# A change to a kernel

A Trainium2 kernel in Tile. Each change is traced through the code before it is run; then its result is given, and at the end why.

## The inputs

From the reference program:

~~~python
D_MODEL = 1024
BATCH = 1
SEQ = 512
DEPTH = 1
CHUNK = 64
Q_BLOCK = 128
MEM_LEN = 256
HEAD_DIM = 64
BR_W = 512
N_BRANCH = 4
A_HEADS = BR_W // (2 * HEAD_DIM)
F_HEADS = BR_W // HEAD_DIM
CONV_W = BR_W
CONV_K = 31
SC_W = BR_W
SC_K = 3
IN_COLS = 3 * BR_W + (3 * BR_W + F_HEADS) + 2 * CONV_W + 3 * SC_W
X_HEADS = 4
X_HEAD_DIM = 128
X_W = X_HEADS * X_HEAD_DIM
D_FF = 2816
FFN_K = 3
EPS = 1e-6
kernel_name = "hybrid_parallel_gated_streaming_encoder"
_drawn_inputs = setup_inputs
def setup_inputs(seed: int = 0) -> dict:
    key = jax.random.key(seed)
    ks = iter(jax.random.split(key, 48))
    L, D = DEPTH, D_MODEL
    def nrm(shape, scale):
        return jax.random.normal(next(ks), shape, jnp.float32) * scale
    def gain(shape):
        return 1.0 + nrm(shape, 0.05)
    return {
        "x": nrm((BATCH, SEQ, D), 1.0),
        "mem": nrm((BATCH, MEM_LEN, D), 1.0),
        "norm_mix_pre": gain((L, D)),
        "norm_mix_post": gain((L, D)),
        "w_in": nrm((L, D, IN_COLS), D ** -0.5),
        "b_fgt": 2.0 + nrm((L, F_HEADS), 0.1),
        "lam_q1": nrm((L, HEAD_DIM), 0.1),
        "lam_k1": nrm((L, HEAD_DIM), 0.1),
        "lam_q2": nrm((L, HEAD_DIM), 0.1),
        "lam_k2": nrm((L, HEAD_DIM), 0.1),
        "diff_norm": gain((L, 2 * HEAD_DIM)),
        "b_glu": nrm((L, 2 * CONV_W), 0.02),
        "conv_dw": nrm((L, CONV_K, CONV_W), CONV_K ** -0.5),
        "conv_dw_b": nrm((L, CONV_W), 0.02),
        "conv_ln_g": gain((L, CONV_W)),
        "conv_ln_b": nrm((L, CONV_W), 0.02),
        "sc_w": nrm((L, SC_K, SC_W), SC_K ** -0.5),
        "w_branch": nrm((L, N_BRANCH, BR_W, D), BR_W ** -0.5),
        "w_gate": nrm((L, D, N_BRANCH * D), D ** -0.5),
        "b_gate": nrm((L, N_BRANCH * D), 0.02),
        "w_out": nrm((L, D, D), D ** -0.5),
        "norm_x_pre": gain((L, D)),
        "norm_x_post": gain((L, D)),
        "norm_mem": gain((L, D)),
        "w_xq": nrm((L, D, X_W), D ** -0.5),
        "w_xkv": nrm((L, D, 2 * X_W), D ** -0.5),
        "w_xo": nrm((L, X_W, D), X_W ** -0.5),
        "norm_ffn_pre": gain((L, D)),
        "norm_ffn_post": gain((L, D)),
        "w_up": nrm((L, D, 2 * D_FF), D ** -0.5),
        "ffn_dw": nrm((L, FFN_K, 2 * D_FF), FFN_K ** -0.5),
        "ffn_dw_b": nrm((L, 2 * D_FF), 0.02),
        "w_down": nrm((L, D_FF, D), D_FF ** -0.5),
    }
def setup_inputs(seed=0):
    import zlib
    import numpy as np
    out = dict(_drawn_inputs(seed))
    spreads = {}
    factors = {'b_fgt': 40.664,
     'lam_q1': 200.0,
     'lam_k2': 200.0,
     'b_glu': 7.569,
     'conv_dw_b': 4.499,
     'conv_ln_g': 2.99,
     'conv_ln_b': 8.0,
     'b_gate': 8.0,
     'ffn_dw_b': 4.171,
     'diff_norm': 3.879,
     'lam_k1': 8.0}
    for name, (base, spread) in spreads.items():
        noise = np.random.default_rng([zlib.crc32(name.encode()), seed]).standard_normal(out[name].shape)
        drawn = base * np.exp(spread * noise) if base else spread * noise
        out[name] = __import__('jax').numpy.asarray(drawn.astype(out[name].dtype))
    for name, factor in factors.items():
        out[name] = (out[name] * factor).astype(out[name].dtype)
    return out
~~~

## The kernel

This version passes the check below. Parts that the changes do not touch are left out, as marked.

~~~python
import math
from collections import deque
from contextlib import ExitStack
from types import SimpleNamespace
import concourse.bass as bass
import concourse.tile as tile
from concourse import mybir
from concourse._compat import with_exitstack
F32 = mybir.dt.float32
F32R = mybir.dt.float32r
AF = mybir.ActivationFunctionType
ALU = mybir.AluOpType
AX = mybir.AxisListType
PSUM = bass.MemoryType.PSUM
DRAM = bass.MemoryType.DRAM
P = 128
S = 512
D = 1024
NT = S // P
NK = D // P
BR = 512
HD = 64
MEM = 256
DFF = 2816
NF = DFF // P
EPS = 1e-6
WB = 2 * 520
LINE = 256
HALF_SHIFT = 16
BIG = -float(2.0 ** 100)
LAMBDA_INIT = 0.8 - 0.6 * math.exp(-0.3 * 0)
O_AQ, O_AK, O_AV, O_FQ, O_FK, O_FV, O_FG = 0, 512, 1024, 1536, 2048, 2560, 3072
O_CA, O_CG, O_SX, O_SB, O_SC = 3080, 3592, 4104, 4616, 5128
class Background:
    def __init__(self, rate, width):
        self.queue, self.rate, self.width = [], rate, width
        self.clock = self.last = self.credit = 0.0
    def add(self, gen, name):
        self.queue.append([name, gen, 0.0])
    def step(self, task):
        try:
            cost, wait = next(task[1])
        except StopIteration:
            self.queue.remove(task)
            return 0.0
        task[2] = self.clock + wait
        return cost
    def tick(self):
        self.credit = min(self.credit + (self.clock - self.last) * self.rate, 4.0)
        self.last = self.clock
# ... lines 51 to 58 stand in the diff
def hybrid_layer(ctx: ExitStack, tc: tile.TileContext, a: dict, out: bass.AP):
    nc = tc.nc
    V, A, G, PE, SP = nc.vector, nc.scalar, nc.gpsimd, nc.tensor, nc.sync
    gp = ctx.enter_context(tc.tile_pool(name="g", bufs=1))
    psum = ctx.enter_context(tc.tile_pool(name="ps", bufs=4, space=PSUM))
    dram = ctx.enter_context(tc.tile_pool(name="dr", bufs=1, space=DRAM))
    turn_of = SimpleNamespace(n=0, shared=True)
    def bank(tag=None):
        if tag is None:
            turn_of.n += 1
            tag = "av" if turn_of.shared and turn_of.n % 2 else "mm"
        return psum.tile([P, 512], F32, tag=tag, name=f"ps_{tag}", bufs=2)
    def share(shared):
        return None, None, lambda: vars(turn_of).update(n=1, shared=shared)
    x_d, mem_d = a["x"][0], a["mem"][0]
    w_in, w_gate, w_out = a["w_in"][0], a["w_gate"][0], a["w_out"][0]
    w_branch, w_xq, w_xkv, w_xo = a["w_branch"][0], a["w_xq"][0], a["w_xkv"][0], a["w_xo"][0]
    w_up, w_down = a["w_up"][0], a["w_down"][0]
    ident = gp.tile([P, P], F32, name="ident")
    G.memset(ident, 0.0)
    G.affine_select(out=ident, in_=ident, pattern=[[-1, P]], compare_op=ALU.not_equal, fill=1.0,
                    base=0, channel_multiplier=1)
    nhalf = gp.tile([P, 8], F32, name="nhalf")
    G.memset(nhalf[:, :4], -0.5)
    G.memset(nhalf[:, 4:], EPS)
    eps = nhalf[:, 4:]
    small = {n: gp.tile([P, k], F32, name=n) for n, k in (("lam", 1), ("bfg", 8), ("s_dn", 1))}
    ht_tiles = [gp.tile([P, NK, S], F32R, tag=n, name=n) for n in ("hth", "htl")]
    w_tiles, w_used = {}, {"wh": 0, "wl": 0}
    def space(pool, name, n):
        if n:
            pool.tile([P, n // 4], F32, name=name)
    for i in range(8):
        n = ("wh", "wl")[i % 2]
        w_tiles[n, i // 2] = gp.tile([P, WB], F32R, tag=f"{n}{i // 2}", name=n)
        if i == 0:
            small.update((n, gp.tile([P, k], F32, name=n)) for n, k in (("s_b_gate", 32), ("s_b_glu", 8), ("s_ln_g", 4)))
        elif i < 6:
            n = ("fz_raw", "fz", "fe", "fu", "fd")[i - 1]
            small[n] = gp.tile([P, NT * 8], F32, name=n)
            space(gp, f"gap{i}", -4 * WB % LINE - 128)
        elif i == 6:
            space(gp, f"gap{i}", -4 * WB % LINE)
    small.update((n, gp.tile([P, k], F32, name=n)) for n, k in (("cq", NT * 8), ("s_ln_b", 4)))
    space(gp, "gap7", 160)
    def weights_tile(kind):
# ... lines 105 to 107 left out
    def split(ps, hi, lo, scale=None):
# ... lines 109 to 116 left out
    def load_raw(src, shape, order=same, more=False):
        n = int(math.prod(shape[1:]))
        if more:
# ... lines 120 to 123 left out
            ns.xr.append(raw)
        else:
            raw = gp.tile([P, WB], F32, tag="wr", name="wr", bufs=2)
# ... lines 127 to 144 left out
    bg = Background(0.7, 2)
    def run_blocks(jobs, ahead=3):
        jobs = iter(jobs)
        pending = []
        def fetch():
            while True:
# ... lines 151 to 153 left out
                if job[1] is None:
                    pending.append((job[0]() if callable(job[0]) else job[0] or (), job[2]))
                else:
                    pending.append((load_weights(*job[:2], *job[3:]), job[2]))
# ... lines 158 to 161 left out
        while pending:
# ... lines 163 to 166 left out
            bg.tick()
    def matmul(ps, lhs, rhs, start, stop):
        PE.matmul(ps, lhs, rhs, start=start, stop=stop)
        bg.clock += max(int(math.prod(rhs.shape[1:])), 256) * 0.00042
    def transpose(ps, x, n=P):
        PE.transpose(ps, x, ident[:n, :n])
        bg.clock += 0.107
# ... lines 174 to 177 left out
    def channel_major(ps, w, act, sl=slice(0, S)):
        hi, lo = w
        nk = hi.shape[1]
        for k in range(nk):
            mm3(ps[:, sl], hi[:, k, :], lo[:, k, :], act[0][:, k, sl], act[1][:, k, sl], k == 0, k == nk - 1)
            if k == 3 < nk - 1:
                bg.tick()
# ... lines 185 to 200 left out
    def normed(pool, x_t, gain, y_t, ends=None):
# ... lines 202 to 207 left out
        if ends is not None:
            ends.append(end.ins)
        return y_t
    def to_channels(y_t, act, t):
        sl = slice(t * P, (t + 1) * P)
        for half in range(2):
            ps = bank("tr")
# ... lines 215 to 221 left out
        return (gp.tile([P, NK, S], F32R, tag="hth", name="hth"),
                gp.tile([P, NK, S], F32R, tag="htl", name="htl"))
    ht = new_ht()
    tc.swap_default_side()
    m1 = tc.tile_pool(name="m1", bufs=1)
    m1p = m1.__enter__()
# ... lines 228 to 232 left out
    def e4(dtype=F32):
        return m1p.tile([P, 2, S], dtype, tag="e", name="e", bufs=3)
# ... lines 235 to 241 left out
    gain_row = m1p.tile([P, D], F32, tag="pth", name="gain_row", bufs=2)
    keep(G.memset(gain_row[:, 512:], 0.0))
    ones = m1p.tile([P, P], F32, tag="fbias", name="ones", bufs=2)
# ... lines 245 to 249 left out
    space(m1p, "gap10", 64)
    xs = m1p.tile([P, NT, D], F32, tag="v", name="xs")
    space(m1p, "gap11", LINE - 64)
# ... lines 253 to 257 left out
    G.memset(mask_a[0:HD, S - HD:S], BIG)
# ... lines 259 to 261 left out
    for t in range(2, NT):
# ... lines 263 to 277 left out
    for i, plan in enumerate(plans):
        r_t = m1p.tile([P, P], F32, tag="fbias" if i == 2 else "ck", name=f"rows{i}", bufs=2)
# ... lines 280 to 284 left out
        rows.append((r_t, n))
    gain = [bank("sc"), bank("sc")]
    glu = [bank("mm") for _ in range(2)]
# ... lines 288 to 294 left out
    for t in range(2):
        y_t = m1p.tile([P, D], F32, tag="ptl", name="nt", bufs=2)
        parts = [m1p.tile([P, 1], F32, tag=f"st_s{i}", name=f"st_s{i}", bufs=2) for i in range(2)]
# ... lines 298 to 300 left out
        y01.append(y_t)
        parts01.append(parts)
    for _ in range(3):
        busy(256)
    for t in range(2):
        r01.append(rstd_of(m1p, parts01[t]))
    wa = [m1p.tile([P, 6 * S], F32R, tag="qk", name="wa", bufs=2)[:, HALF_SHIFT:HALF_SHIFT + 4 * S].rearrange(
        "p (a b) -> p a b", a=4) for _ in range(2)]
    space(m1p, "gap12", 32)
# ... lines 310 to 318 left out
    def turn(t, half):
        ps = turned[t, half] = bank("av" if half else "tr")
# ... lines 321 to 366 left out
    w_g = [split_weights(*raw, V, lambda ins: casts.append(keep(ins)), HALF_SHIFT) for raw in raw_g]
    glu.extend(bank("av") for _ in range(2))
    for i in range(2):
        for p in range(3):
            first_half(i, p, w_g[i], glu[2:])
            if p == 2 - 2 * i:
                with tc.issue_after(casts[-1].ins):
                    y_t = normed(m1p, xs[:, 2 + i], gain, m1p.tile([P, D], F32, tag="ptl", name="nt", bufs=2))
# ... lines 375 to 378 left out
    def to_columns():
        for i, (r_t, n) in enumerate(rows):
            ps = bank("tr")
# ... lines 382 to 384 left out
            par.append(t)
    def scaled(name, n, factor):
        t = small[f"s_{name}"]
# ... lines 388 to 397 left out
    lam, bfg = small["lam"], small["bfg"]
    class Sums:
        def __init__(self, w, pairs, tile, queue, name):
            self.w, self.tile, self.queue, self.held = w, tile, queue, {}
            self.pairs, self.dram = pairs, dram.tile([pairs * P, 2 * D], F32, name=name)
        def load(self, q):
            if q < self.pairs:
                self.held[q] = [self.tile() for _ in range(2)]
                for i, x in enumerate(self.held[q]):
                    self.queue.dma_start(x, self.w[(2 * q + i) * P:(2 * q + i + 1) * P, :])
        def add(self, q):
            (b11, b12), (b21, b22) = ((x[:, :S], x[:, S:]) for x in self.held[q])
            V.tensor_tensor(b22, b22, b12, ALU.subtract)
            V.tensor_tensor(b12, b12, b11, ALU.subtract)
            V.tensor_tensor(b11, b22, b11, ALU.add)
            V.tensor_tensor(b21, b21, b11, ALU.subtract)
        def store(self, q):
            for i, x in enumerate(self.held.pop(q)):
                self.queue.dma_start(self.dram[q * P:(q + 1) * P, i * D:(i + 1) * D], x)
# ... lines 417 to 433 left out
    def seven_banks(phase):
        names = (("M2", "sc"), ("M3", "tr"), ("M4", "mm")) if phase else (("M1", "sc"), ("M6", "tr"), ("M5", "mm"),
                                                                         ("M7", "av"))
        return {name: [bank(tag) for _ in range(2)] for name, tag in names}
# ... lines 438 to 443 left out
    def taps(dst, src, w, n):
        for k in range(n - 1):
            s = n - 1 - k
            ins = V.scalar_tensor_tensor(dst[:, s:], src[:, :S - s], w(k), dst[:, s:], ALU.mult, ALU.add)
        return ins
    conv_u, conv_y = y8(F32), y8(F32)
    def c_jobs():
        st = {}
        def done(j, part, ps):
            if part == 0:
                st[j] = e4()
                A.activation(st[j][:, 0], ps, AF.Identity, bias=half["glu"][:, j:j + 1], scale=0.5)
                return
            e = st.pop(j)
            A.activation(e[:, 1], ps, AF.Tanh, bias=half["glu"][:, 4 + j:5 + j], scale=0.5)
            V.scalar_tensor_tensor(conv_u[:, j], e[:, 1], 1.0, e[:, 0], ALU.add, ALU.mult)
            bg.add(conv_task(j), "conv")
        def body_second(hi, lo):
            finish_init()
            for j in range(2):
                for part in range(2):
# ... lines 465 to 472 left out
                    done(j, part, ps)
        yield w_g[0], None, body_second
        for j in range(2, 4):
            for part in range(2):
                def body(hi, lo, j=j, part=part):
                    ps = bank()
                    channel_major(ps, (hi, lo), ht)
                    done(j, part, ps)
                yield *cols(w_in, (O_CG if part else O_CA) + j * P), body, V, keep if j == 2 else same
    def lam_task():
        keep(G.dma_start(bfg, a["b_fgt"][0].partition_broadcast(P)))
        e = e4()
        vec = e[:, 0, :6 * HD].rearrange("p (i c) -> p i c", i=6)
# ... lines 486 to 496 left out
    def conv_task(j):
        n = 31
        dst, src = conv_y[:, j], conv_u[:, j]
        with tc.issue_after(conv_ends[j - 2]) if j > 1 else ExitStack():
            V.tensor_scalar(dst, src, pc("conv_dw", 30 * 4 + j), pc("conv_b", j), ALU.mult, ALU.add)
        yield 0.5, 0.0
        for k in range(n - 1):
            s = n - 1 - k
            ins = V.scalar_tensor_tensor(dst[:, s:], src[:, :S - s], pc("conv_dw", k * 4 + j), dst[:, s:],
                                         ALU.mult, ALU.add)
            if k == n - 2:
                conv_ends.append(ins.ins)
            yield 0.66, 0.0
    def squares(dst, src, n):
        V.transpose(dst.rearrange("p (b n c) -> p n b c", b=4, c=32), src.rearrange("p (n b c) -> p n b c", b=4, c=32))
    def turn(dst, src, n, between, name, blocks_first=False):
# ... lines 513 to 521 left out
        for b in range(4):
            G.dma_start(dst[b * 32:b * 32 + 32].rearrange("r (i x) -> r i x", i=4), form[b])
        yield 0.0, 5.0
    def conv_norm_task():
        xn = m1p.tile([P, 5, S], F32, tag="qk", name="xn", bufs=2)
        tok, chan = (dram.tile([P, NT * S], F32, name=n) for n in ("conv_tok", "conv_chan"))
        yield 0.0, 2.0
        while len(conv_ends) < 4:
            yield 0.0, 0.5
        sq = conv_u.rearrange("p j c -> p (j c)").rearrange("p (b t j c) -> p j t b c", b=4, t=NT, j=4)
        for j in range(4):
            V.transpose(sq[:, j], conv_y[:, j].rearrange("p (t b c) -> p t b c", t=NT, b=4))
# ... lines 534 to 540 left out
        tokens = xn[:, :4].rearrange("p a (t x) -> p t a x", t=NT)
        sq = conv_y.rearrange("p j c -> p (j c)").rearrange("p (a j t c) -> p t a j c", a=4, j=4, t=NT)
        for t in range(NT):
            st = m1p.tile([P, 6], F32, tag="bn6", name="bn6", bufs=2)
            mv = m1p.tile([P, 2], F32, tag="bn2", name="bn2", bufs=2)
            V.bn_stats(st, tokens[:, t])
            V.bn_aggr(mv, st)
            r = rstd_of(m1p, [mv[:, 1:2]])
            V.tensor_scalar(tokens[:, t], tokens[:, t], mv[:, 0:1], r, ALU.subtract, ALU.mult)
            yield 1.5, 0.0
        for t in range(NT):
# ... lines 552 to 559 left out
        turned_y = xn[:, :4].rearrange("p b (j t c) -> p j t b c", j=4, t=NT)
        while "d" in y:
# ... lines 562 to 564 left out
        for j in range(4):
            e = e4()
            one, two = (e[:, i].rearrange("p (t b c) -> p t b c", t=NT, b=4) for i in range(2))
            A.activation(one, turned_y[:, j], AF.Identity, bias=pc("ln_b", j), scale=pc("ln_g", j))
            A.activation(two, turned_y[:, j], AF.Tanh, bias=half["ln_b"][:, j:j + 1], scale=half["ln_g"][:, j:j + 1])
            V.scalar_tensor_tensor(e[:, 0], e[:, 1], 1.0, e[:, 0], ALU.add, ALU.mult)
            split(e[:, 0], y["c"][0][:, j], y["c"][1][:, j], 0.5)
            yield 1.4, 1.0
    def d_jobs():
        y["d"] = (y8b(), y8b())
        for j in range(4):
            st = {}
            def body_x(hi, lo, st=st):
                ps = bank()
                channel_major(ps, (hi, lo), ht)
                st["e"] = e4()
                A.copy(st["e"][:, 0], ps)
            def body_c(hi, lo, j=j, st=st):
                ps = bank()
                channel_major(ps, (hi, lo), ht)
                e = st["e"]
                V.tensor_tensor(e[:, 0], ps, e[:, 0], ALU.mult)
                V.tensor_scalar(e[:, 1], e[:, 0], pc("sc_w", 8 + j), None, ALU.mult)
                taps(e[:, 1], e[:, 0], lambda k: pc("sc_w", k * 4 + j), 3)
            def body_b(hi, lo, j=j, st=st):
                ps = bank()
                channel_major(ps, (hi, lo), ht)
                e = st["e"]
                V.tensor_tensor(e[:, 1], ps, e[:, 1], ALU.mult)
                split(e[:, 1], y["d"][0][:, j], y["d"][1][:, j])
            yield *cols(w_in, O_SX + j * P), body_x
            yield *cols(w_in, O_SC + j * P), body_c
            yield *cols(w_in, O_SB + j * P), body_b
    def v_jobs(c0, dst):
        st = {}
        for kb in range(4):
            def body(hi, lo, kb=kb):
                if kb == 0:
                    st["ps"] = [bank() for _ in range(NT)]
                if kb == 3:
                    v = m1p.tile([P, 2, NT, BR], F32R, tag="v", name="v")
                    dst.append((v[:, 0], v[:, 1]))
                for t in range(NT):
                    sl = slice(t * P, (t + 1) * P)
                    for k in range(2):
                        kk = kb * 2 + k
                        mm3(st["ps"][t], ht[0][:, kk, sl], ht[1][:, kk, sl], hi[:, k], lo[:, k],
                            kk == 0, kk == NK - 1)
                    if kb == 3:
# ... lines 614 to 627 stand in the diff
                low = V.tensor_tensor(qk[rows[1 - c], c], ps[r], qk[r, c].bitcast(F32), ALU.subtract)
# ... lines 629 to 635 stand in the diff
                A.copy(qk[rows[1 - c], 2 + c], ps[r])
                V.tensor_tensor(qk[r, 4 + c], ps[r], qk[r, 2 + c].bitcast(F32), ALU.subtract)
            then(qk)
        yield *cols(w_in, cq + j * P), body_q
        yield *cols(w_in, ck + j * P), body_k
    def scores(ps, qk, c, q0, w):
        q = slice(q0, q0 + P)
        matmul(ps[:, :w], qk[:, c, q], qk[:, 2 + c, :w], True, False)
        matmul(ps[:, :w], qk[:, c, q], qk[:, 4 + c, :w], False, True)
    def to_keys_major(e, n, pt_h, pt_l, local):
        ps = bank("tr")
        for kt in range(n):
            transpose(ps[:, kt * P:(kt + 1) * P], e[:, kt * P:(kt + 1) * P])
        sl = slice(local * P, (local + 1) * P)
        split(ps[:, :n * P].rearrange("p (k c) -> p k c", k=n), pt_h[:, :n, sl], pt_l[:, :n, sl])
    def values(ps, terms, pt, half):
        n = 2 * half + 2
        for kt in range(n):
            q0 = P if kt == n - 1 else 0
            passes = terms(kt)
            for i, (v, p) in enumerate(passes):
                matmul(ps[:, half * 256 + q0:half * 256 + 256], v, pt[p][:, kt, q0:256],
                       kt == 0 and i == 0, kt == n - 1 and i == len(passes) - 1)
    def pt_tiles():
        return (m1p.tile([P, 4, 256], F32R, tag="pth", name="pth", bufs=2),
# ... lines 661 to 666 stand in the diff
            if step in (3, 5):
                if av is None:
                    av = bank("av")
                vh, vl = (x[:, :, h * P:(h + 1) * P] for x in v[0])
                values(av, lambda kt: ((vh[:, kt], 0), (vh[:, kt], 1), (vl[:, kt], 0)), pt, step // 2 - 1)
            cost = 0.0
            if 1 <= step <= 4:
                if step in (1, 3):
                    pt = pt_tiles()
# ... lines 676 to 681 stand in the diff
                for c in range(2):
                    ps = bank("sc")
                    scores(ps, qk, c, qt * P, w)
                    V.tensor_tensor_reduce(e[:, c, :w], ps[:, :w], mask_a[:, S - w:], scale=1.0,
                                           scalar=-3.0e38, op0=ALU.add, op1=ALU.max,
                                           accum_out=st[:, c:c + 1])
                V.tensor_scalar(st[:, 2:4], st[:, 0:2], -HD ** -0.5, None, ALU.mult)
                for c in range(2):
                    A.activation(e[:, c, :w], e[:, c, :w], AF.Exp, bias=st[:, 2 + c:3 + c],
                                 scale=HD ** -0.5, accum_out=st[:, 4 + c:5 + c])
                V.reciprocal(st[:, 6:8], st[:, 4:6])
                V.tensor_scalar(st[:, 7:8], st[:, 7:8], lam, None, ALU.mult)
                A.activation(e[:, 1, :w], e[:, 1, :w], AF.Copy, scale=st[:, 7:8])
                V.scalar_tensor_tensor(e[:, 0, :w], e[:, 0, :w], st[:, 6:7], e[:, 1, :w], ALU.mult,
                                       ALU.subtract)
                cost += 0.6 + 0.0035 * w
# ... lines 698 to 703 stand in the diff
        yield from turn(x, o, NT, sq, f"head_tok{h}")
        A.activation(sq, x, AF.Square, scale=1.0 / math.sqrt(P))
        ms = m1p.tile([P, NT], F32, tag="ms4", name="ms4", bufs=2)
        V.tensor_reduce(ms, sq.rearrange("p (a t c) -> p t a c", a=4, t=NT), AX.XY, ALU.add)
        r = rstd_of(m1p, [ms], NT)
        x4 = x.rearrange("p (a t c) -> p a t c", a=4, t=NT)
        V.tensor_tensor(x4, x4, r.unsqueeze(1).unsqueeze(3).to_broadcast([P, 4, NT, 32]), ALU.mult)
        yield 1.5, 1.0
        o = head_tile("ck")
        sq = head_tile("fbias")
        yield from turn(o, x, NT, sq, f"head_chan{h}", True)
        if "a" not in y:
            y["a"] = (y8b(), y8b())
        z = head_tile("fbias")
        A.activation(z.rearrange("p (t b c) -> p t b c", t=NT, b=4), o.rearrange("p (b t c) -> p t b c", b=4, t=NT),
                     AF.Identity, scale=half["dn"])
        split(z, y["a"][0][:, h], y["a"][1][:, h])
        yield 0.6, 0.0
    crows = dram.tile([8, S], F32, name="crows")
    cq = small["cq"].rearrange("p (t h) -> p t h", t=NT)
    def vf_jobs(dst):
        ps, held = {}, []
        groups = ((0, 256), (256, 520))
        def products(kb, tokens):
            hi, lo = held[kb]
            for t in tokens:
                sl = slice(t * P, (t + 1) * P)
                for k in range(2):
                    kk = kb * 2 + k
                    for g, (c0, c1) in enumerate(groups):
                        mm3(ps[t, g][:, :c1 - c0], ht[0][:, kk, sl], ht[1][:, kk, sl], hi[:, k, c0:c1],
                            lo[:, k, c0:c1], kk == 0, kk == NK - 1)
        def done(t):
            for g in range(2):
                hs = slice(4 * g, 4 * g + 4)
                split(ps[t, g][:, :256].rearrange("p (h c) -> p h c", h=4), dst[0][:, t, hs, 0], dst[0][:, t, hs, 1])
            V.tensor_copy(dst[1][:, t], ps[t, 1][:, 256:264])
        for kb in range(4):
# ... lines 742 to 757 stand in the diff
                done(2)
                done(3)
                forget_gates(dst[1])
            yield *cols(w_in, O_FV, BR + 8, kb * 2, 2), body
    def forget_gates(z_raw):
        def tmp(n):
            return small[n].rearrange("p (t h) -> p t h", t=NT)
        z, e, u, d = tmp("fz"), tmp("fe"), tmp("fu"), tmp("fd")
        V.tensor_tensor(z, z_raw, bfg.unsqueeze(1).to_broadcast([P, NT, 8]), ALU.add)
        V.scalar_tensor_tensor(d, z, -1.0, z, ALU.mult, ALU.max)
        A.activation(e, d, AF.Exp, scale=-1.0)
        V.tensor_scalar(u, e, 1.0, None, ALU.add)
        A.activation(d, u, AF.Ln)
        V.tensor_scalar(z, z, 0.0, None, ALU.min)
        V.tensor_tensor(z, z, d, ALU.subtract)
        V.tensor_scalar(d, u, -1.0, None, ALU.add)
        V.tensor_tensor(d, e, d, ALU.subtract)
        V.reciprocal(u, u)
        V.tensor_tensor(d, d, u, ALU.mult)
        V.tensor_tensor(z, z, d, ALU.subtract)
        row = e4()
        rz = e4()
        G.memset(rz[:8, 1], 1.0)
        pz = bank("sc")
        for kt in range(NT):
            transpose(pz[:8, kt * P:(kt + 1) * P], z[:, kt])
        A.mul(rz[:8, 0], pz[:8, :], HD ** 0.5)
        V.tensor_tensor_scan(row[:8, 0], rz[:8, 1], rz[:8, 0], 0.0, ALU.mult, ALU.add)
        G.dma_start(crows, row[:8, 0])
        pq = bank("tr")
        for t in range(NT):
            transpose(pq[:, t * 8:(t + 1) * 8], row[:8, 0, t * P:(t + 1) * P], 8)
        V.tensor_copy(cq, pq[:, :NT * 8].rearrange("p (t c) -> p t c", t=NT))
    f_steps = {-1: 6}
    def f_task(p, qk, v):
        f_steps[p] = 0
        while f_steps[p - 1] < 4:
            yield 0.0, 0.5
        ck = []
        for j in range(2):
            t = m1p.tile([P, S], F32, tag="ck", name="ck", bufs=2)
            G.dma_start(t, crows[2 * p + j:2 * p + j + 1, :].rearrange("a s -> (a s)").partition_broadcast(P))
            ck.append(t)
        yield 0.0, 2.0
        while p == 0 and (O_FQ, 1) not in query_ends:
            yield 0.0, 0.5
        es, pts, av = {}, None, None
        for step in range(6):
            if step in (3, 5):
                if av is None:
                    av = [bank("av"), bank("av")]
                for j in range(2):
                    hl = v[0][:, :, 2 * p + j]
                    values(av[j], lambda kt: ((hl[:, kt], 0), (hl[:, kt], 1)), pts[j], step // 2 - 1)
            while step == 1 and f_steps[p - 1] < 6:
                yield 0.0, 0.5
            f_steps[p] = step + 1
            cost = 0.0
            if 1 <= step <= 4:
                if step in (1, 3):
                    pts = [pt_tiles() for _ in range(2)]
                e = es.pop(step - 1)
                for j in range(2):
                    to_keys_major(e[:, j], step, pts[j][0], pts[j][1], (step - 1) % 2)
                cost += 0.1 + 0.3 * step
            if step < 4:
                qt, w = step, (step + 1) * P
                e = es[qt] = e4()
                st = m1p.tile([P, 8], F32, tag="st8", name="st8", bufs=4)
                for j in range(2):
                    head = 2 * p + j
                    bias = m1p.tile([P, S], F32, tag="fbias", name="fbias", bufs=2)
                    G.tensor_scalar(bias[:, :w], ck[j][:, :w], -1.0, cq[:, qt, head:head + 1],
# ... lines 831 to 833 left out
                    ps = bank("sc")
                    scores(ps, qk, j, qt * P, w)
                    with tc.issue_after(query_ends[O_FQ, 1]) if p + step == 0 else ExitStack():
# ... lines 837 to 839 left out
                V.tensor_scalar(st[:, 2:4], st[:, 0:2], -HD ** -0.5, None, ALU.mult)
                for j in range(2):
                    A.activation(e[:, j, :w], e[:, j, :w], AF.Exp, bias=st[:, 2 + j:3 + j],
                                 scale=HD ** -0.5, accum_out=st[:, 4 + j:5 + j])
                V.reciprocal(st[:, 6:8], st[:, 4:6])
                for j in range(2):
                    V.tensor_scalar(e[:, j, :w], e[:, j, :w], st[:, 6 + j:7 + j], None, ALU.mult)
                cost += 0.6 + 0.0038 * w
            yield cost, 4.5
        if "f" not in y:
            y["f"] = (y8(), y8())
        e = e4()
        for j in range(2):
            A.copy(e[0:HD, j], av[j][HD:P])
            V.tensor_tensor(e[j * HD:(j + 1) * HD, 0], av[j][0:HD], e[0:HD, j], ALU.add)
        split(e[:, 0], y["f"][0][:, p], y["f"][1][:, p])
        yield 1.8, 0.0
    first_branch = 3
    def gate_blocks(n, key, dst=lambda m: acc[m], last=None):
        for m0 in range(0, NK, 2):
            st = {}
            def body_g(hi, lo, m, st=st):
                ps = bank()
                channel_major(ps, (hi, lo), ht)
                e = m2p.tile([P, S], F32, tag="ge", name="ge", bufs=2)
                A.activation(e, ps, AF.Tanh, bias=half["gate"][:, n * 8 + m:n * 8 + m + 1], scale=0.5)
                st[m] = e
            def body_b(hi, lo, m0=m0, st=st):
                for i in range(2):
                    m = m0 + i
                    ps = bank()
                    channel_major(ps, (hi[:, :, i * P:(i + 1) * P], lo[:, :, i * P:(i + 1) * P]), y[key])
                    e = st[m]
                    if n == first_branch:
                        V.scalar_tensor_tensor(acc[m], e, 1.0, ps, ALU.add, ALU.mult)
                    else:
                        V.scalar_tensor_tensor(e, e, 1.0, ps, ALU.add, ALU.mult)
                        V.tensor_tensor(dst(m), acc[m], e, ALU.add)
                    if last is not None:
                        last(m)
            for i in range(2):
                yield *cols(w_gate, n * D + (m0 + i) * P), lambda hi, lo, m=m0 + i, f=body_g: f(hi, lo, m)
            yield *cols(w_branch[n], m0 * P, 2 * P, 0, 4), body_b
    va, vf = [], []
    ns = SimpleNamespace()
# ... lines 885 to 891 stand in the diff
        yield from d_jobs()
        yield then(lambda: bg.add(conv_norm_task(), "conv"))
        wide = m1p.tile([P, NT, D], F32, tag="v", name="wide")
        free = iter([wide[:, i] for i in (0, 1, 2, 3) * 2])
        ns.out_sums = out_sums = Sums(w_out, NK // 2, lambda: next(free), SP, "out_sums")
        steps = {5: (out_sums.load, 0), 6: (out_sums.load, 1), 9: (out_sums.add, 0), 10: (out_sums.store, 0),
                 11: (out_sums.add, 1)}
        for i, job in enumerate(gate_blocks(3, "d")):
            yield job
            if i in steps:
                yield then(lambda f=steps[i]: f[0](f[1]))
        yield then(lambda: y.pop("d"))
        vj = v_jobs(O_AV, va)
        yield then(lambda: (out_sums.store(1), out_sums.load(2), out_sums.load(3)) and None)
        for f, q in ((out_sums.add, 2), (out_sums.add, 3)):
            yield next(vj)
# ... lines 908 to 923 stand in the diff
            yield from kv_blocks(p)
            for _ in range(4):
                yield next(ga)
        yield then(lambda: bg.drain("f"))
    def new_pool(name, right):
        if right:
            tc.swap_default_side()
        pool = tc.tile_pool(name=name, bufs=1, reuse_waits="tile")
        handle = pool.__enter__()
        if right:
            tc.swap_default_side()
        return pool, handle
    def close(pool):
        pool.__exit__(None, None, None)
    def stage(tag, name):
        return ns.xm.tile([P, D], F32, tag=tag, name=name)
    def open_last_branch():
        close(m1)
        close(m2b)
        ns.xm_, ns.xm = new_pool("xm", True)
        ns.mt = (ns.xm.tile([P, NK, MEM], F32R, tag="mth", name="mth"),
                 ns.xm.tile([P, NK, MEM], F32R, tag="mtl", name="mtl"))
        ns.kx = (ns.xm.tile([P, 4, MEM], F32R, name="kxh"), ns.xm.tile([P, 4, MEM], F32R, name="kxl"))
        ns.gain = stage("s0", "g_mem")
        G.dma_start(ns.gain, a["norm_mem"][0].partition_broadcast(P))
        bg.add(mem_task(), "mem")
        ns.mix_, ns.mixp = new_pool("mix", True)
        ns.mix, ns.mix_parts, ns.wide = {}, {}, None
        qa = [mix_tile("qa0", 4)]
        hl = [[mix_tile(f"m{i}{q}", 4, F32R) for i in range(2)] for q in range(NK // 2)]
        qa.append(mix_tile("qa1", 4))
        ns.mix_a, ns.mix_b, ns.mix_hl = qa, mix_tile("qb", 12), hl
    def mix_tile(tag, n, dtype=F32):
        return ns.mixp.tile([P, n, S // 2], dtype, tag=tag, name="mix")
    def mix_place(m):
        if m % 2 == 0:
            q = m // 2
            ns.mix[q] = (ns.mix_a.pop(0) if ns.mix_a else mix_tile(f"qa{q % 2}", 4)), ns.mix_b[:, 3 * q:3 * q + 3]
        return ns.mix[m // 2][m % 2][:, 0:2].rearrange("p a b -> p (a b)")
    def mix_done(m):
        if m % 2:
            activation_sums(*ns.mix[m // 2], V)
            mix_split(0, m // 2)
    def mix_split(phase, q):
        x = ns.mix[q][phase]
        n = x.shape[1]
        hi, lo = (t[:, :n] for t in ([mix_tile(f"m{i}{q}", 4, F32R) for i in range(2)] if phase else ns.mix_hl[q]))
        split(x, hi, lo, 0.5)
        ns.mix_parts[phase, q] = hi, lo
    def mem_task():
        for t in range(2):
# ... lines 975 to 980 left out
            yield from turn(y_t, y_t, NK, m_t, f"mem_chan{t}")
# ... lines 982 to 986 left out
    def kx_jobs():
        for h in range(4):
            def body(hi, lo, h=h):
                ps = bank()
# ... lines 991 to 993 left out
    def vx_jobs():
        st = {}
        for kb in range(4):
            def body(hi, lo, kb=kb):
                if kb == 0:
                    st["ps"] = [bank() for _ in range(2)]
# ... lines 1000 to 1011 left out
    def last_branch_jobs():
        yield then(open_last_branch)
# ... lines 1014 to 1016 left out
        yield share(True)
        yield from gf
    def half_norm(ps, gain, dst, i):
# ... lines 1020 to 1022 left out
        A.activation(junk, ps, AF.Square, scale=1.0 / math.sqrt(D), accum_out=ms)
        V.tensor_tensor(dst[:, sl], ps, gain[:, sl], ALU.mult)
# ... lines 1025 to 1036 left out
    def load_x(t):
        if t < NT:
            ns.x[t] = ns.work.tile([P, D], F32, tag="xin", name="xin", bufs=2)
            G.dma_start(ns.x[t], x_d[t * P:(t + 1) * P, :])
    def open_mix_out():
# ... lines 1042 to 1044 left out
        ns.out = [resp.tile([P, D], F32, name=f"res{t}") for t in range(NT)]
        ns.work_, ns.work = new_pool("work", False)
        ns.mix_u = ns.work.tile([P, 2, S], F32, tag="mix_u", name="mix_u")
        ns.wide = gp.tile([P, NK // 2, D], F32, tag="hth", name="wide")
# ... lines 1049 to 1054 left out
    def mix_out_jobs():
# ... lines 1056 to 1059 left out
        raws, banks, held, ms = [], {}, [], {}
        cuts = [slice(i * S, (i + 1) * S) for i in range(2)]
        def load(n):
            while len(raws) < min(n, len(jobs)):
                phase, q, job = jobs[len(raws)]
                if ns.wide is None:
                    raw = gp.tile([P, WB], F32, tag="wr", name="wr", bufs=2)[:, :D]
# ... lines 1067 to 1070 left out
                raws.append(raw)
# ... lines 1072 to 1111 left out
        def ends():
            for name, t, token, i in (("M2", 0, 0, 0), ("M3", 0, 0, 1), ("M2", 1, 1, 0), ("M3", 1, 1, 1),
# ... lines 1114 to 1119 left out
                if (token, 1 - i) in ms:
                    if token == 0:
                        ns.hx = new_ht()
                    bg.add(norm_task(token, [ms[token, 0], ms[token, 1]], ns.out[token], ns.x[token], ns.pre, ns.hx),
                           f"n{token // 2}")
                bg.tick()
        def body(n, ws):
            phase, q, job = jobs[n]
            if (q, job) == (0, 0):
                banks.update(seven_banks(phase))
            if n >= len(jobs) - 3:
                held.append((n, ws))
# ... lines 1132 to 1148 left out
    def cross_task(h, half):
        ps = bank("sc")
# ... lines 1151 to 1166 left out
        while half == 1 and (h, 0) in ns.pt:
            yield 0.0, 0.5
        ps = bank("tr")
# ... lines 1170 to 1178 left out
    def xq_jobs():
        held = []
        for h in range(4):
            def body(hi, lo, h=h):
                held.append((hi, lo))
                def part(h, half):
                    sl = slice(half * 256, (half + 1) * 256)
                    ps = bank()
                    (channel_major if h else by_pass)(ps, held[h], ns.hx, sl)
                    split(ps[:, sl], ns.xq[0][:, h, sl], ns.xq[1][:, h, sl])
                    bg.add(cross_task(h, half), f"x{half}")
                    bg.tick()
                if h == 0:
                    bg.drain("n0")
                part(h, 0)
                if h == 3:
                    bg.drain("n1")
# ... lines 1196 to 1198 left out
    def cross_values(half):
        bg.drain(f"x{half}")
        for j in range(2):
            ps = bank()
# ... lines 1203 to 1212 left out
        bg.tick()
# ... lines 1214 to 1220 left out
    def cross_out_jobs():
        held = []
        for b in range(4):
            def body(hi, lo, b=b):
                held.append((hi, lo))
                if b < 3:
                    return
                for t in range(NT):
# ... lines 1229 to 1232 left out
                    for half in range(2):
                        ps = bank()
# ... lines 1235 to 1238 left out
                        ms.append(half_norm(ps, ns.post, o, half))
                        bg.tick()
                    bg.add(norm_task(t, ms, o, ns.out[t], ns.pre, ns.hf), f"n{t // 2}")
                    bg.tick()
            yield *cols(w_xo, b // 2 * 512, 512, b % 2 * 2, 2), body
    def open_ffn():
        bg.drain("n1")
# ... lines 1246 to 1254 left out
    def up_jobs():
        st, held = {}, []
        def done(j, i, ps):
            if i == 0:
                st[j] = ns.fp.tile([P, 2, S], F32, tag="c", name="c", bufs=2)
            c, ch = st[j], i * NF + j
            st["first"] = A.activation(c[:, i], ps, AF.Identity, bias=pc("fb", ch), scale=pc("fdw2", ch)).ins
            st["taps"] = taps(c[:, i], ps, lambda k: pc("fdw01", k * 44 + ch), 3).ins
            if i == 1:
                th = ns.fp.tile([P, S], F32, tag="th", name="th")
                A.activation(th, c[:, 0], AF.Tanh, scale=0.5)
                V.scalar_tensor_tensor(th, th, 1.0, c[:, 0], ALU.add, ALU.mult)
                x = ns.quart[j // 2]
                V.scalar_tensor_tensor(x[j % 2][:, 0:2].rearrange("p a b -> p (a b)"), th, 0.5, c[:, 1],
                                       ALU.mult, ALU.mult)
                if j % 2:
                    activation_sums(*x, G)
        for n in range(2 * NF):
            def body(hi, lo, n=n):
                j, i = divmod(n, 2)
                if n > 3:
                    ps = bank()
                    channel_major(ps, (hi, lo), ns.hf)
                    done(j, i, ps)
# ... lines 1279 to 1283 left out
                if n == 0:
                    bg.drain("n0")
                ps = bank(("mm", "sc")[n % 2])
                (channel_major if n else by_pass)(ps, (hi, lo), ns.hf, slice(0, S // 2))
                held.append((j, i, ps, (hi, lo)))
                if n == 3:
                    open_ffn()
                    for j, i, ps, w in held:
                        (channel_major if i or j else by_pass)(ps, w, ns.hf, slice(S // 2, S))
                        done(j, i, ps)
# ... lines 1294 to 1298 left out
    def down_jobs():
        pairs, hold, half = NF // 2, 4, S
        order = [(phase, q) for phase in range(2) for q in range(pairs)]
        raws, parts, held, banks = [], {}, [], {}
        def load(n):
            while len(raws) < min(n, 2 * len(order)):
# ... lines 1305 to 1307 left out
                raws.append(raw)
# ... lines 1309 to 1311 left out
        def activations(phase, q):
            if (phase, q) == (0, 0):
                hi, lo = (gp.tile([P, WB], F32R, tag="wr", name="wr", bufs=2) for _ in range(2))
            elif (phase, q) == (1, pairs - 1):
                hi, lo = (ns.fp.tile([P, D], F32R, tag=f"qa{i}", name="a3") for i in range(2))
# ... lines 1317 to 1344 left out
        def step(name, t, q, a, w, phase, cut=slice(0, S), ps=None):
# ... lines 1346 to 1352 left out
        def square(x, i, pieces=1):
            n, ms = S // pieces, []
            for c in range(pieces):
                ms.append(ns.fp.tile([P, 1], F32, tag=f"pm{i}", name=f"pm{i}", bufs=4))
# ... lines 1357 to 1363 left out
                m1 = gp.tile([P, WB], F32, tag="wr", name="wr", bufs=2)
# ... lines 1365 to 1369 left out
                    V.tensor_tensor(u[:, t], parts["m1"][:, t], banks["M6"][t], ALU.add)
# ... lines 1371 to 1382 left out
        def result(t, i, x, dst, pieces=1):
# ... lines 1384 to 1387 left out
            V.tensor_tensor(dst, x, ns.post[:, gains[i]], ALU.mult)
# ... lines 1389 to 1398 left out
        def ends():
            m1, u, z7, z = (parts[n] for n in ("m1", "u", "z7", "z"))
            waiting = None
            def whole(name, t, x, pieces=1):
                for c in range(pieces):
                    cut = slice(c * S // pieces, (c + 1) * S // pieces)
                    ps = bank("av") if c else None
                    for q, job, ws in held:
                        for (n, a), w in zip(SEVEN[1, job], ws):
                            if n == name:
                                step(name, t, q, a, w, 1, cut, ps)
# ... lines 1410 to 1417 left out
            spare.append(gp.tile([P, WB], F32, tag="wr", name="wr", bufs=2)[:, :D])
# ... lines 1419 to 1433 left out
        def body(phase, q, job, ws):
            if (q, job) == (0, 0):
                banks.update(seven_banks(phase))
            if phase and q >= pairs - hold:
                held.append((q, job, ws))
# ... lines 1439 to 1441 left out
            for (name, a), w in zip(SEVEN[phase, job], ws):
                for t in range(2):
                    step(name, t, q, a, w, phase)
# ... lines 1445 to 1450 left out
    def all_jobs():
        yield from mixer_jobs()
        yield from last_branch_jobs()
        yield then(lambda: bg.drain("mem"))
        yield then(open_mix_out)
        yield from mix_out_jobs()
        yield from kx_jobs()
        yield from vx_jobs()
        yield then(open_cross)
        yield from xq_jobs()
        yield then(open_cross_out)
        yield from cross_out_jobs()
        yield from up_jobs()
        yield from down_jobs()
# ... lines 1465 to 1471 left out
def kernel(**inputs):
# ... lines 1473 to 1475 left out
    from concourse import mybir as _mybir
    from concourse.bass_utils import run_bass_kernel_spmd as _run
# ... lines 1478 to 1488 left out
~~~

## The check

Each version is built for the chip and then run in the instruction-level simulator with its race detector on. The run must end, and the outputs must be finite and agree with the reference within bounds. A version can fail by a data race, a semaphore race, a deadlock, NaN or inf, wrong values, a read of memory that it has not written, or a refusal by the build. The simulator fills memory that was never written with NaN and refuses most reads of bytes that still belong to an earlier tile. Tile gives a tile its slot at its first write; tiles of one tag take their slots in the order in which the code first writes them, while other ready work may be reordered; a deadlock over slots is found when the kernel is built. The race detector takes semaphore waits and drains, with what follows from them, as order. Queue order serves between TensorE's matmuls and transposes, except in the row-tile case below; on another engine it does not order a compute instruction's write after an earlier compute instruction's read, whatever the distance. It also counts as data races, when nothing orders them, two engines on one PSUM bank and 32-partition quadrant, reads included; two matmuls from different row tiles of one tiling mode into one bank and quadrant; and two Pool instructions in which different Q7 cores both read or both write the same 16 partitions, the cores being counted from each operand's start partition. A wait on an engine's compute instruction covers its earlier compute instructions. Most reads of SBUF or PSUM bytes last written under another tensor's name are refused, padding included.

## Change 1, to the kernel above

~~~diff
--- before.py
+++ after.py
@@ -51,8 +51,8 @@
         for task in list(self.queue[:self.width]):
             while self.credit > 0 and task in self.queue and task[2] <= self.clock:
                 self.credit -= self.step(task)
-    def drain(self, name):
-        while any(t[0] == name for t in self.queue):
+    def drain(self, name, done=lambda: False):
+        while not done() and any(t[0] == name for t in self.queue):
             for task in [t for t in self.queue if t[0] == name][:self.width]:
                 self.step(task)
 @with_exitstack
@@ -614,14 +614,14 @@
                         split(st["ps"][t], dst[0][0][:, t], dst[0][1][:, t])
             yield *cols(w_in, c0, BR, kb * 2, 2), body
     query_ends = {}
-    def qk_jobs(cq, ck, j, then):
+    def qk_jobs(cq, ck, j, then, tag=None):
         st = {}
         rows = (slice(0, HD), slice(HD, P))
         def body_q(hi, lo):
             qk = st["qk"] = m1p.tile([P, 6, S], F32R, tag="qk", name="qk", bufs=2)
             for c, r in enumerate(rows):
                 G.memset(qk[rows[1 - c], 4 + c].bitcast(F32), 0.0)
-            ps = bank()
+            ps = bank(tag)
             channel_major(ps, (hi, lo), ht)
             for c, r in enumerate(rows):
                 A.copy(qk[r, c], ps[r])
@@ -629,7 +629,7 @@
             query_ends[cq, j] = low.ins
         def body_k(hi, lo):
             qk = st["qk"]
-            ps = bank()
+            ps = bank(tag)
             channel_major(ps, (hi, lo), ht)
             for c, r in enumerate(rows):
                 A.copy(qk[r, 2 + c], ps[r])
@@ -661,6 +661,7 @@
                 m1p.tile([P, 4, 256], F32R, tag="ptl", name="ptl", bufs=2))
     def head_tile(tag):
         return m1p.tile([P, S], F32, tag=tag, name=f"head_{tag}", bufs=2)
+    heads_at = {}
     def a_task(h, qk, v):
         es, pt, av = {}, None, None
         for step in range(6):
@@ -676,6 +677,7 @@
                 to_keys_major(es.pop(step - 1)[:, 0], step, pt[0], pt[1], (step - 1) % 2)
                 cost += 0.1 + 0.15 * step
             if step < 4:
+                heads_at[h] = step
                 qt, w = step, (step + 1) * P
                 e = es[qt] = e4()
                 st = m1p.tile([P, 8], F32, tag="st8", name="st8", bufs=4)
@@ -698,6 +700,7 @@
             if step == 5:
                 o = head_tile("ck")
                 A.copy(o, av)
+                heads_at[h] = "values"
             yield cost, 3.5
         sq = head_tile("fbias")
         x = head_tile("ck")
@@ -742,16 +745,17 @@
             def body(hi, lo, kb=kb):
                 held.append((hi, lo))
                 if kb == 0:
-                    dst.append(m1p.tile([P, NT, 8, 2, HD], F32R, tag="v", name="v"))
-                    dst.append(small["fz_raw"].rearrange("p (t h) -> p t h", t=NT))
-                    ps.update({(t, g): bank(("mm", "av")[g]) for t in range(2) for g in range(2)})
+                    ps.update({(t, g): bank(("mm", "sc")[g]) for t in range(2) for g in range(2)})
                 products(kb, (0, 1))
                 if kb < 3:
                     return
+                bg.drain("a3", lambda: heads_at[3] == "values")
+                dst.append(m1p.tile([P, NT, 8, 2, HD], F32R, tag="v", name="v"))
+                dst.append(small["fz_raw"].rearrange("p (t h) -> p t h", t=NT))
                 done(0)
                 done(1)
                 bg.tick()
-                ps.update({(t, g): bank(("mm", "av")[g]) for t in range(2, 4) for g in range(2)})
+                ps.update({(t, g): bank(("mm", "sc")[g]) for t in range(2, 4) for g in range(2)})
                 for b in range(4):
                     products(b, (2, 3))
                     bg.tick()
@@ -885,7 +889,7 @@
     def then(f):
         return None, None, f
     def kv_blocks(p):
-        return qk_jobs(O_FQ, O_FK, p, lambda qk: bg.add(f_task(p, qk, vf), "f"))
+        return qk_jobs(O_FQ, O_FK, p, lambda qk: bg.add(f_task(p, qk, vf), "f"), None if p else "av")
     def mixer_jobs():
         yield from c_jobs()
         yield then(lambda: bg.add(lam_task(), "lam"))
@@ -908,16 +912,19 @@
             yield then(lambda f=f, q=q: f(q))
             yield then(lambda q=q: out_sums.store(q))
         yield from vj
-        yield share(False)
         gc = gate_blocks(2, "c")
         for h, n in enumerate((0, 2, 4, 6)):
-            yield from qk_jobs(O_AQ, O_AK, h, lambda qk, h=h: bg.add(a_task(h, qk, va), "a"))
+            yield from qk_jobs(O_AQ, O_AK, h, lambda qk, h=h: bg.add(a_task(h, qk, va), "a3" if h == 3 else "a"))
+            if n == 0:
+                yield share(False)
             if n:
                 yield then(lambda: bg.drain("conv"))
             for _ in range(n):
                 yield next(gc)
         yield then(lambda: bg.drain("a"))
+        yield then(lambda: bg.drain("a3", lambda: heads_at.get(3) in (3, "values")))
         yield from vf_jobs(vf)
+        yield then(lambda: bg.drain("a3"))
         yield from kv_blocks(0)
         ga = gate_blocks(0, "a")
         for p in range(1, 4):
~~~

### Trace

1. The hunks, in order.
   - `drain` gains a `done` predicate, tested before each round.
   - `qk_jobs` gains `tag`, passed to both `bank` calls.
   - `heads_at` is new host bookkeeping: the step number is set for steps 0 to 3, and `"values"` after `A.copy(o, av)`.
   - `vf_jobs`: the `g == 1` PSUM banks move from tag "av" to "sc". The `vf` tile and `fz_raw` view are created at `kb == 3`, after a partial drain of "a3".
   - `kv_blocks(0)` uses tag "av".
   - `mixer_jobs`: `share(False)` moves behind head 0's pair, head 3's task is named "a3", and its drain is cut into three.

2. PSUM budget. `bank` uses tags "mm", "av", "sc", "tr" with `bufs=2`. Each `[P, 512]` F32 tile is 2 KiB, so four tags fill 8 banks, as before. No SBUF tile is added: the `vf` tile keeps tag "v", and `heads_at` is a Python dict.

3. `share(False)`. For `n == 0` the pair runs with `shared` still true, so `body_q` and `body_k` take one "av" and one "mm" bank in some order. Can head 0's `av` collide? `a_task(0)` is added by `then(qk)` at the end of `body_k`, after both banks have had their reads emitted. `share` is a job whose lambda is the third item, so it runs in body order and is not advanced by the prefetch. `v_jobs`' four banks are read at `kb == 3`, before head 0. From head 1 on, `bank()` gives "mm". This closes.

4. Naming. Heads 0 to 2 are "a", head 3 is "a3". Does `drain("a")` with a3 paused exceed tag "e" (`bufs=3`)? `tick` serves `self.queue[:self.width]` with width 2, so a3 can start only when at most one earlier task remains. In each step `es.pop(step - 1)` is read by the transposes before `es[qt] = e4()`, so a task holds one live e. Two tasks make two live tiles, and the third slot stays free. "pth"/"ptl" hold one per task, since step 3's `values` precedes the new `pt_tiles()`.

5. Tags "ck" and "fbias" in the tails (`bufs=2`). Could a3 stop with `o` held while a2 still needs two "ck" slots? Six gate jobs lie between head 3's pair and `drain("a")`, and four more plus head 3's pair between head 2's addition and head 3's. A full channel-major block of 8 k-steps at 512 columns, if `mm3` is three matmuls, adds about 24 × 0.215 = 5.2 to the clock. Head 2 therefore leads by about six such blocks, near 30, against roughly 3.5 per step plus waits of 5 in the tail. With a2 first in the queue, a3 at step 5 before a2 leaves its tail is not indicated. The middle of `turn` is left out, so this is closed by distance rather than exactly.

6. First a3 drain: `heads_at.get(3) in (3, "values")`. If a3 stands after step 1, trips 2 and 3 run. At step 3 `heads_at[3] = 3` is set early in the body, but `done` is tested only after `next` returns at `yield cost, 3.5`. So step 3's scores, its `V.tensor_tensor_reduce` reads of both "sc" banks and its last e tile are all emitted. What remains of a3 is step 4 (`to_keys_major`, "tr"), step 5 (`values` into `av`) and the tail.

7. `vf_jobs`, `kb == 0`: (0,0) mm, (0,1) sc, (1,0) mm, (1,1) sc. Both "mm" and both "sc" banks are held through `kb == 3`. Does anything ask for them meanwhile? Ticks run only a3: step 4 takes "tr", and step 5 uses the `av` got at step 3. The printed end of `turn` is DMA and `squares` is a vector transpose. "conv" was drained before head 1's gate blocks. No request for a held tag occurs. Widths are 256 and 264 columns, each in its own bank, so a `start` at `kk == 0` clears no other group; the Trainium skill says a first matmul clears written bits over its whole bank and quadrants.

8. `kb == 3`: `products(3, (0, 1))`, then `bg.drain("a3", lambda: heads_at[3] == "values")`. The key exists, by step 6. Afterwards step 5's `values` matmuls, reading `va` in the single "v" slot, are emitted, followed by `A.copy(o, av)`. Only then does `done(0)` write `vf` for the first time, so its slot waits on readers earlier in code order. Were any reader of `va` later, a cycle could follow if that read depended on work behind vf's write, but heads 0 to 2 are finished by `drain("a")`, and a3's tail reads only `o`, `x`, `sq`, `z`. Closed.

9. Does the drained step 5 wait on anything behind `done(0)`? With step 4 it needs `pt`, `va`, the "tr" and `av` banks and a "ck" slot for `o`, none held by vf. The PE stream runs products, step 4 transposes, values, then the next products. `done(0)` and `done(1)` release mm and sc before the second `ps.update` is written at `products(b, (2, 3))`. `held` keeps the four weight pairs as it did.

10. `dst` order: `append(vf)` and `append(fz_raw)` precede `done(0)`, which indexes `dst[0]` and `dst[1]`. `done(0)`..`done(3)` write all four token tiles before `forget_gates(dst[1])` reads them. `f_task` reads `v[0]` only later. Within `forget_gates`, `pz = bank("sc")` follows `done(3)`'s reads of "sc", `pq` takes "tr", and `row`, `rz` take two e slots while a3's tail holds none.

11. After vf, `drain("a3")` ends the tail, so `z` is written into `y["a"]` before `gate_blocks(0, "a")`, and "ck"/"fbias" are free for `f_task(0)`. `y["a"]` is created under the `"a" not in y` guard.

12. `kv_blocks(0)` takes two "av" banks. a3's `av` was read by `A.copy` already. `f_task(0)` takes its two "av" at step 3, after both were read, one in `body_q` and one in `body_k`. For p of 1 to 3 the tag is `None`, giving "mm". `query_ends` keys and the `issue_after` edge are unchanged. The "qk" slots of heads 2 and 3 had their last scores emitted by step 3.

13. Ordering between engines comes from Tile's dependency tracking, and no added operand changes engine or memory: splits read PSUM from V or A, and GpSimd receives no PSUM operand. Neighbouring Pool work includes DMA issue and existing memsets on unrelated tiles.

14. Weighing. The riskiest new access is the first write of `vf` over `va` in the single "v" slot; the drain to `"values"` ahead of `done(0)` closes it. Next is vf's hold on "sc", closed by the drain through step 3. The "ck" overlap of step 5 is the remaining doubt. The forecast is that the version passes.

Verdict before the run: it passes the check (chance of passing: 84 in 100).

### Result

The version passed the check. It also gave the right result on a Trainium2 chip.

## Why change 1 passed

A near version deadlocked:

~~~text
DeadlockException: Deadlock detected!
Tile wide_5412 (needed by I-5423, InstDMACopy from kernel.py::425) is waiting for a slot of tag 'hth' of pool 'g' (bufs=1); all of that tag's slots are held by hth_74.
Tile qk_3958 (needed by I-3959, InstMemset from kernel.py::623) is waiting for a slot of tag 'qk' (without tag= or offset=, a tile's tag is its name) of pool 'm1' (bufs=2); all of that tag's slots are held by qk_3394, qk_3489.
Tile head_ck_3475 (needed by I-3567, InstDMACopy from kernel.py::523) is waiting for a slot of tag 'ck' of pool 'm1' (bufs=2); all of that tag's slots are held by ck_3479, ck_3481.
[cut]
~~~

From that version to this one:

~~~diff
--- before.py
+++ after.py
@@ -662,5 +662,5 @@
     def head_tile(tag):
         return m1p.tile([P, S], F32, tag=tag, name=f"head_{tag}", bufs=2)
-    summed = []
+    heads_at = {}
     def a_task(h, qk, v):
         es, pt, av = {}, None, None
@@ -678,4 +678,5 @@
                 cost += 0.1 + 0.15 * step
             if step < 4:
+                heads_at[h] = step
                 qt, w = step, (step + 1) * P
                 e = es[qt] = e4()
@@ -700,5 +701,5 @@
                 o = head_tile("ck")
                 A.copy(o, av)
-                summed.append(h)
+                heads_at[h] = "values"
             yield cost, 3.5
         sq = head_tile("fbias")
@@ -749,5 +750,5 @@
                 if kb < 3:
                     return
-                bg.drain("a3", lambda: 3 in summed)
+                bg.drain("a3", lambda: heads_at[3] == "values")
                 dst.append(m1p.tile([P, NT, 8, 2, HD], F32R, tag="v", name="v"))
                 dst.append(small["fz_raw"].rearrange("p (t h) -> p t h", t=NT))
@@ -922,10 +923,11 @@
                 yield next(gc)
         yield then(lambda: bg.drain("a"))
+        yield then(lambda: bg.drain("a3", lambda: heads_at.get(3) in (3, "values")))
         yield from vf_jobs(vf)
+        yield then(lambda: bg.drain("a3"))
         yield from kv_blocks(0)
         ga = gate_blocks(0, "a")
         for p in range(1, 4):
             yield from kv_blocks(p)
-            yield then(lambda: bg.drain("a3"))
             for _ in range(4):
                 yield next(ga)
~~~

The place most easily broken is tag "ck" (`bufs=2`), shared by `head_tile("ck")` in the tail of `a_task` and by the two `ck` tiles of `f_task`. Here `drain("a3")` stands right after `vf_jobs(vf)`, before `kv_blocks(0)` adds `f_task(0)`. Every tail tile of head 3 is thus written before `f_task` writes its first `ck`.

The near version had that drain inside the loop, after `kv_blocks(p)`. The tail and `f_task(0)` then ran interleaved. Its message shows it: `head_ck_3475`, needed by DMA I-3567 in `turn`, waits while `ck_3479` and `ck_3481` hold both slots. `f_task` reads both until its last score step, and the last of those Pool reads (`G.tensor_scalar`) come later in the code, since `f_task(0)` waits for pair 1's `body_q` and the drain after `kv_blocks(1)` writes out the rest of the tail. Each such read also writes an "fbias" tile, whose slot comes after those of the tail's second `sq` and `z`, and `z` derives from the waiting `o`, so neither side moves. This last link is read from the code, with part of `turn` left out; the message names only the "ck" wait. `qk_3958` waiting on `qk_3394` and `qk_3489`, and `wide_5412` on `hth_74`, are likely knock-on waits.

The deciding rule is the one stated with the check, and the message bears it out: a slot is taken at first write, and `head_ck_3475`, made earlier, came to its first write only after two later tiles had both slots. The other added line, the drain to `(3, "values")`, keeps head 3's "sc" requests ahead of `vf_jobs`' hold on "sc". The cut message does not show that case; it is not run alone.

The trace in hindsight. The forecast was right. Step 11 decided it: the late `drain("a3")` ends the tail, so '"ck"/"fbias" are free for `f_task(0)`'. Step 14 ranked the "v" slot first, though the near version's message names "ck".

Step 8 is false in "a3's tail reads only `o`, `x`, `sq`, `z`": it also reads `ms`, `r` and `half["dn"]`. None of these is `va`, so its conclusion stands.

Step 5 rested on distance, on an assumed three matmuls in `mm3` and on the left-out middle of `turn`; the build settles that no slot deadlock comes from it. Step 7 leaned on the printed part of `turn`.

To carry over. When a background task's drain is moved past the point where another task is added, compare the pool tags both use: if together they need more than `bufs` slots, check whose first writes come last in the emitted order.
